# A change to a kernel

A Trainium2 kernel in Tile for eight cores. Each change is traced through the code before it is run; then its result is given, and at the end why.

## The inputs

From the reference program:

~~~python
D_MODEL = 1024
BATCH = 1
SEQ = 256
DEPTH = 1
N_MEM = 256
ML_HEADS = 4
ML_DQK = 128
ML_DV = 256
ML_CHUNK = 64
ML_CONV = 4
FX_HEADS = 8
FX_DH = 128
FX_BLOCK = 128
CA_HEADS = 4
CA_DH = 256
N_EXPERTS = 32
TOP_K = 4
D_FF = D_MODEL
SWIGLU_LIMIT = 7.0
SWIGLU_ALPHA = 1.702
EPS = 1e-5
N_BRANCH = 3
ML_QK_W = ML_HEADS * ML_DQK
ML_V_W = ML_HEADS * ML_DV
FX_W = FX_HEADS * FX_DH
CA_W = CA_HEADS * CA_DH
BRANCH_W = 1024
SPLITS = (ML_QK_W, ML_QK_W, ML_V_W, ML_HEADS, ML_HEADS, ML_V_W,
          FX_W, FX_W, FX_W, FX_HEADS, CA_W, N_BRANCH * D_MODEL)
D_IN_PROJ = 2 * ML_QK_W + 2 * ML_V_W + 2 * ML_HEADS + 3 * FX_W + FX_HEADS + CA_W + N_BRANCH * D_MODEL
kernel_name = "hybrid_mlstm_fox_memxattn_moe"
_drawn_inputs = setup_float32
def setup_float32(seed: int = 0) -> dict:
    key = jax.random.key(0)
    ks = jax.random.split(key, 24)
    f32 = jnp.float32
    nrm = lambda k, shape, s: jax.random.normal(k, shape, f32) * s
    Ld = DEPTH
    return {
        "x": nrm(ks[0], (BATCH, SEQ, D_MODEL), 1.0),
        "mem": nrm(ks[1], (BATCH, N_MEM, D_MODEL), 1.0),
        "norm_mix": 1.0 + nrm(ks[2], (Ld, D_MODEL), 0.1),
        "w_in": nrm(ks[3], (Ld, D_MODEL, D_IN_PROJ), D_MODEL ** -0.5),
        "b_ml_gates": jnp.concatenate([nrm(ks[4], (Ld, ML_HEADS), 0.1),
                                       3.0 + nrm(ks[5], (Ld, ML_HEADS), 0.5)], axis=-1),
        "conv_ml": nrm(ks[6], (Ld, ML_CONV, 2 * ML_QK_W), ML_CONV ** -0.5),
        "ml_head_norm": 1.0 + nrm(ks[7], (Ld, ML_V_W), 0.1),
        "b_fx_gate": 1.0 + nrm(ks[8], (Ld, FX_HEADS), 0.5),
        "norm_mem": 1.0 + nrm(ks[9], (Ld, D_MODEL), 0.1),
        "w_mem_kv": nrm(ks[10], (Ld, D_MODEL, 2 * CA_W), D_MODEL ** -0.5),
        "w_branch": nrm(ks[11], (Ld, N_BRANCH, BRANCH_W, D_MODEL), BRANCH_W ** -0.5),
        "w_out": nrm(ks[12], (Ld, D_MODEL, D_MODEL), D_MODEL ** -0.5),
        "norm_moe": 1.0 + nrm(ks[13], (Ld, D_MODEL), 0.1),
        "w_router": nrm(ks[14], (Ld, D_MODEL, N_EXPERTS), D_MODEL ** -0.5),
        "b_router": nrm(ks[15], (Ld, N_EXPERTS), 0.01),
        "w_exp_in": nrm(ks[16], (Ld, N_EXPERTS, D_MODEL, 2 * D_FF), D_MODEL ** -0.5),
        "b_exp_in": nrm(ks[17], (Ld, N_EXPERTS, 2 * D_FF), 0.01),
        "w_exp_out": nrm(ks[18], (Ld, N_EXPERTS, D_FF, D_MODEL), D_FF ** -0.5),
        "b_exp_out": nrm(ks[19], (Ld, N_EXPERTS, D_MODEL), 0.01),
        "norm_final": 1.0 + nrm(ks[20], (D_MODEL,), 0.1),
    }
def setup_float32(seed=0):
    import zlib
    import numpy as np
    out = dict(_drawn_inputs(seed))
    spreads = {}
    factors = {'b_exp_in': 8.0, 'b_exp_out': 8.0}
    for name, (base, spread) in spreads.items():
        noise = np.random.default_rng([zlib.crc32(name.encode()), seed]).standard_normal(out[name].shape)
        drawn = base * np.exp(spread * noise) if base else spread * noise
        out[name] = __import__('jax').numpy.asarray(drawn.astype(out[name].dtype))
    for name, factor in factors.items():
        out[name] = (out[name] * factor).astype(out[name].dtype)
    return out
def setup_inputs():
    return {k: jnp.asarray(v).astype(jnp.bfloat16) for k, v in setup_float32(0).items()}
~~~

## The kernel

This version passes the check below. Parts that the changes do not touch are left out, as marked.

~~~python
import numpy as np
from concourse import mybir
import concourse.bass as bass
BF = mybir.dt.bfloat16
F32 = mybir.dt.float32
AF = mybir.ActivationFunctionType
OP = mybir.AluOpType
AX = mybir.AxisListType
E8 = ("core_a", "core_b", "hbm")
GROUPS = [list(range(8))]
EPS = 1e-5
NEG = -1e30
CAP = 64
NEW = 21
PIN = (mybir.EngineType.PE, mybir.EngineType.Activation, mybir.EngineType.DVE)
IFENG = PIN + (mybir.EngineType.Pool,)
O_MLQ, O_MLK, O_MLV, O_MLI, O_MLF, O_MLO = 0, 512, 1024, 2048, 2052, 2056
O_FXQ, O_FXK, O_FXV, O_FXF, O_CAQ, O_G = 3080, 4104, 5128, 6152, 6160, 7184
def input_shard_spec():
    return {
        "w_exp_in": (None, E8, None, None),
        "b_exp_in": (None, E8, None),
        "w_exp_out": (None, E8, None, None),
        "b_exp_out": (None, E8, None),
        "w_branch": (None, None, None, E8),
        "w_out": (None, None, E8),
        "w_router": (None, E8, None),
    }
def _constants():
    p = np.arange(128)
    par = np.zeros((8, 12, 257))
    psel = np.zeros((8, 128, 4))
    psel[:, :, 2:4] = (p[:, None] % 16) * 2 + np.arange(2)[None, :]
    for c in range(8):
        j = c // 2
        par[c, j, 0:128] = -1.0
        par[c, 4 + c, 128:256] = -1.0
        par[c, j, 256] = 1.0
        psel[c, :, c % 2] = 1.0
    return par, psel
def kernel(tc, ins, outs):
# ... lines 42 to 50 left out
    pid_v = nc.vector.partition_id()
    pid_g = nc.gpsimd.partition_id()
    hj = pid // 2
    hj_g = pid_g // 2
    with ExitStack() as st:
        cst = st.enter_context(tc.sbuf_pool(name="cst", bufs=1))
        big = st.enter_context(tc.sbuf_pool(name="big", bufs=1))
        wk = st.enter_context(tc.sbuf_pool(name="wk", bufs=1))
# ... lines 59 to 61 left out
        def pin_order():
            last = {}
            for i_ in list(nc.cur_bb.bb.instructions):
                if i_.engine in PIN:
                    if i_.engine in last:
                        tc.add_manual_dep(i_, last[i_.engine], order_dep, reason="order")
                    last[i_.engine] = i_.name
        def ps(shape, dt=F32):
            return psp.tile(shape, dt, name="ps", tag="ps")
        def acc(i, shape, dt=F32):
            return accp.tile(shape, dt, name=f"acc{i}", tag=f"acc{i}")
        x_sb = big.tile([128, 2, 1024], BF, name="x_sb", tag="b4", bufs=7)
        nc.sync.dma_start(out=x_sb[:], in_=ins["x"][0].rearrange("(a p) d -> p a d", p=128))
        rows = cst.tile([8, 128], BF, name="rows")
        rowsb = cst.tile([2, 128], BF, name="rowsb")
        nc.vector.memset(rowsb[:], 0.0)
        rows2 = cst.tile([48, 128], BF, name="rows2")
# ... lines 79 to 81 left out
        ONES = cst.tile([128, 128], BF, name="ones")
        nc.vector.memset(ONES[:], 1.0)
        zeros = cst.tile([128, 512], BF, name="zeros")
        nc.vector.memset(zeros[:], 0.0)
        def masked(name, src, pattern, mult, cmp, fill, parts=128):
            t = cst.tile([parts, 128], BF, name=name)
            pool_seq.append(nc.gpsimd.affine_select(out=t[:], in_=src[0:parts, 0:128], pattern=pattern, compare_op=cmp, fill=fill, base=0, channel_multiplier=mult))
            return t[:]
        IDENT = masked("ident", ONES, [[1, 128]], -1, OP.is_equal, 0.0)
        late_seq, pool_seq = pool_seq, []
        CQK = masked("cqk", zeros, [[-1, 128]], 1, OP.is_ge, NEG)
        CKQ = masked("ckq", zeros, [[1, 128]], -1, OP.is_ge, NEG)
        BEFORE = masked("before", ONES, [[1, 128]], -1, OP.is_gt, 0.0)
        ONES = ONES[:]
        IOTA = cst.tile([128, 128], BF, name="iota")
        pool_seq.append(nc.gpsimd.iota(IOTA[:], pattern=[[1, 128]], base=0, channel_multiplier=0, allow_small_or_imprecise_dtypes=True))
        IOTA = IOTA[:]
        late_seq, pool_seq = pool_seq, late_seq
        w_in3 = ins["w_in"][0].rearrange("(k p) f -> p k f", p=128)
        warm = cst.tile([1, 8], F32, name="warm")
        nc.vector.memset(warm[:], 0.0)
        nc.scalar.activation(warm[:], warm[:], AF.Exp)
        g_if = cst.tile([128, 8, 16], BF, name="g_if")
        with nc.allow_non_contiguous_dma("gate columns"):
            nc.sync.dma_start(out=g_if[:, :, 0:8], in_=w_in3[:, :, O_MLI:O_MLI + 8])
            nc.sync.dma_start(out=g_if[:, :, 8:16], in_=w_in3[:, :, O_FXF:O_FXF + 8])
        def pdma(dst, src):
            pool_seq.append(nc.gpsimd.dma_start(out=dst, in_=src))
        pdma(rowsb[0:1, 0:4], ins["b_ml_gates"][0:1, 4:8])
        pdma(rowsb[0:1, 4:12], ins["b_fx_gate"][0:1, :])
        pdma(rowsb[1:2, 0:4], ins["b_ml_gates"][0:1, 0:4])
        par = cst.tile([12, 257], F32, name="par")
        loads, cost = [], []
        def load(dst, src, units):
            loads.append(nc.sync.dma_start(out=dst, in_=src))
            cost.append(units)
        half = []
        def wload(src, ncol, units=1.0):
            if ncol == 256:
                t = ew.tile([128, 8, 256], BF, name="ew", tag="ew")[:]
            elif half:
                t = half.pop()
            else:
                t2 = ew.tile([128, 2, 8, 128], BF, name="ew", tag="ew")
                half.append(t2[:, 1])
                t = t2[:, 0]
            load(t, src, units)
            return t
        def wcol(off, ncol):
            return wload(w_in3[:, :, bass.ds(off, ncol)], ncol)
# ... lines 132 to 138 left out
        m_sb = big.tile([128, 2, 1024], BF, name="m_sb", tag="b4", bufs=7)
# ... lines 140 to 142 left out
        sel = cst.tile([128, 2, 128], BF, name="sel")
        pcol = cst.tile([128, 4], F32, name="pcol")
# ... lines 145 to 153 left out
        wr = cst.tile([128, 32], BF, name="wr")
        br_b = cst.tile([128, 32], BF, name="br_b")
        gf1 = cst.tile([1, 1024], BF, name="gf1")
        b1 = cst.tile([128, 4, 128], BF, name="b1")
        nc.vector.memset(b1[:], 0.0)
        b2 = cst.tile([4, 1024], BF, name="b2")
        x_tok = cst.tile([128, 2, 128], BF, name="x_tok")
        own32 = cst.tile([128, 2, 32], BF, name="own32")
        bsel = cst.tile([128, 2, 8, CAP], BF, name="bsel")
# ... lines 163 to 165 left out
        for e in range(4):
            w1t, w2t = {}, {}
            for c in (0, 4, 1, 5, 2, 6, 3, 7):
                t = ew.tile([128, 8, 256], BF, name="ew", tag="ew")
# ... lines 170 to 172 left out
            for c in range(4):
                t = ew.tile([128, 8, 256], BF, name="ew", tag="ew")
# ... lines 175 to 178 left out
        for i in range(1, len(loads)):
# ... lines 180 to 183 left out
            if ahead >= 1.45:
                tc.add_manual_dep(loads[i].ins, loads[j].ins.name, sync_dep, reason="pace")
        eps2 = cst.tile([128, 2], F32, name="eps2")
        nc.vector.memset(eps2[:], -0.5)
        epsc = cst.tile([128, 1], F32, name="epsc")
        nc.vector.memset(epsc[:], EPS)
        onesr = cst.tile([12, 256], F32, name="onesr")
        nc.vector.memset(onesr[:], 1.0)
        pads = []
        for i in range(2):
            pad = wk.tile([128, 260], F32, name=f"pad{i}")
            nc.vector.memset(pad[:, 0:4], 0.0)
            pads.append(pad)
        mv = wk.tile([128, 2, 257], BF, name="mv")
        nc.vector.memset(mv[:, :, 256:257], 1.0)
        def rstd_pool(dst, var):
            return nc.gpsimd.tensor_tensor(out=dst, in0=var, in1=eps2[:, 0:var.shape[1]], op=OP.pow)
        rs_i = []
        def sumsq(src):
            ss = wk.tile([128, 2], F32, name="ss", bufs=2)
            j1 = wk.tile([128, 1024], BF, name="junk1", bufs=1)
            nc.scalar.activation(j1[:], src[:, 0, :], AF.Square, accum_out=ss[:, 0:1])
            nc.vector.scalar_tensor_tensor(xn[:, 1, :], src[:, 1, :], 1.0, src[:, 1, :], OP.mult, OP.mult, accum_out=ss[:, 1:2])
            var = wk.tile([128, 2], F32, name="var", bufs=2)
            nc.vector.tensor_scalar(var[:], ss[:], 1.0 / 1024, EPS, OP.mult, OP.add)
            rs = wk.tile([128, 2], F32, name="rs", bufs=2)
            rs_i.append(rstd_pool(rs[:], var[:]))
            return rs
        def scaled(src, rs, xn):
            nc.vector.tensor_scalar(xn[:, 0, :], src[:, 0, :], rs[:, 0:1], None, OP.mult)
            nc.vector.tensor_scalar(xn[:, 1, :], src[:, 1, :], rs[:, 1:2], None, OP.mult)
        def transposed(xn, gcols, hT, on_dve):
            for kk in range(2):
# ... lines 217 to 225 left out
                else:
                    for k4 in range(4):
                        k = kk * 4 + k4
                        nc.scalar.activation(hT[:, k, :], tp[:, k4].rearrange("p a t -> p (a t)"), AF.Copy, scale=gcols[:, k:k + 1])
        def projT(dst_ps, w, c0, src, n=128):
            for k in range(8):
                nc.tensor.matmul(dst_ps, lhsT=w[:, k, c0:c0 + n], rhs=src[:, k, :], start=(k == 0), stop=(k == 7))
        def proj(dst_ps, w, src, a):
            for k in range(8):
                nc.tensor.matmul(dst_ps, lhsT=src[:, k, a * 128:(a + 1) * 128], rhs=w[:, k, :], start=(k == 0), stop=(k == 7))
        def warm_pe(n, w=512):
            w_ = ps([128, 512])
            for _ in range(n):
                nc.tensor.matmul(w_[:, 0:w], lhsT=zeros[:, 0:128], rhs=zeros[:, 0:w], start=True, stop=True)
        hT = big.tile([128, 8, 256], BF, name="hT", tag="b4", bufs=7)
        memT = big.tile([128, 8, 256], BF, name="memT", tag="b4", bufs=7)
        xn = wk.tile([128, 2, 1024], BF, name="xn", bufs=1)
# ... lines 243 to 246 left out
        cols = cst.tile([128, 8], F32, name="cols")
        nc.vector.tensor_copy(cols[:], cols_ps[:])
        G_MIX = cols[:, 0:8]
        cols2 = cst.tile([128, 48], F32, name="cols2")
        G_MEM, G_MOE = cols2[:, 8:16], cols2[:, 16:24]
# ... lines 252 to 259 left out
        for h in range(2):
            pool_seq.append(nc.gpsimd.tensor_copy(bsel[:, h], IDENT[:, h * 8:h * 8 + 8].unsqueeze(2).to_broadcast([128, 8, CAP])))
        pdma(wr[:], ins["w_router"][0])
        pdma(br_b[:], ins["b_router"][0:1, :].to_broadcast([128, 32]))
# ... lines 264 to 268 left out
        xs = wk.tile([128, 2, 128], BF, name="xs", tag="fj")
# ... lines 270 to 278 left out
        colsb = cst.tile([128, 2], F32, name="colsb")
        nc.vector.tensor_copy(colsb[:], colsb_ps[:])
        zf = wk.tile([12, 256], F32, name="zf")
        nc.scalar.activation(zf[:], zf_ps[:], AF.Identity, bias=colsb[0:12, 0:1])
        na = wk.tile([12, 256], F32, name="na")
        nc.vector.scalar_tensor_tensor(na[:], zf[:], -1.0, zf[:], OP.mult, OP.min)
        zi = wk.tile([4, 256], F32, name="zi")
        nc.scalar.activation(zi[:], zi_ps[:], AF.Identity, bias=colsb[0:4, 1:2])
        ex = wk.tile([12, 256], F32, name="ex")
        nc.scalar.activation(ex[:], na[:], AF.Exp)
        ln = wk.tile([12, 256], F32, name="ln")
        nc.scalar.activation(ln[:], ex[:], AF.Ln, bias=1.0)
        nc.scalar.activation(warm[:], warm[:], AF.Exp)
        fq_ps = ps([128, 256])
        projT(fq_ps[:], w_fq, 0, hT)
        fk_ps = ps([128, 256])
        projT(fk_ps[:], w_fk, 0, hT)
        fqT = wk.tile([128, 256], BF, name="fqT")
        nc.vector.tensor_scalar(fqT[:], fq_ps[:], 128 ** -0.5, None, OP.mult)
        fkT = wk.tile([128, 256], BF, name="fkT")
        nc.vector.tensor_copy(fkT[:], fk_ps[:])
        fv = wk.tile([128, 2, 128], BF, name="fv")
# ... lines 301 to 304 left out
        ls = wk.tile([12, 256], F32, name="ls")
        nc.vector.scalar_tensor_tensor(ls[:], zf[:], 0.0, ln[:], OP.min, OP.subtract)
        Frow = wk.tile([12, 256], F32, name="Frow")
        nc.vector.tensor_tensor_scan(Frow[:], onesr[:], ls[:], 0.0, OP.mult, OP.add)
        grow = wk.tile([4, 256], F32, name="grow")
        nc.vector.tensor_tensor(out=grow[:], in0=zi[:], in1=Frow[0:4, :], op=OP.subtract)
        Mrow = wk.tile([4, 256], F32, name="Mrow")
        nc.vector.tensor_tensor_scan(Mrow[:], grow[:], grow[:], 0.0, OP.max, OP.max)
        mrow = wk.tile([4, 256], F32, name="mrow")
        pool_seq.append(nc.gpsimd.tensor_tensor(out=mrow[:], in0=Mrow[:], in1=Frow[0:4, :], op=OP.add))
        cols2_ps = ps([128, 48], BF)
        nc.tensor.transpose(cols2_ps[:], rows2[:], IDENT[0:48, 0:48])
# ... lines 317 to 321 left out
        def conv(i, tap0, eng):
            y = wk.tile([128, 256], F32, name=f"cy{i}")
            eng.tensor_scalar(y[:], pads[i][:, 1:257], cols2[:, tap0:tap0 + 1], None, OP.mult)
            for j in range(1, 4):
                eng.scalar_tensor_tensor(y[:], pads[i][:, 1 + j:257 + j], cols2[:, tap0 + j:tap0 + j + 1], y[:], OP.mult, OP.add)
            return y
        cyq = conv(0, 24, nc.vector)
# ... lines 329 to 333 left out
        FXN = par[0:12, 128:256]
# ... lines 335 to 340 left out
        def softmax_exp(s_ps, n, eng):
            nmax = wk.tile([128, 1], F32, name="nmax", bufs=4)
            nc.vector.tensor_reduce(nmax[:], s_ps, AX.X, OP.max, negate=True)
            Pt = wk.tile([128, 256], F32, name="Pt", bufs=3)
            sm = wk.tile([128, 1], F32, name="sm", bufs=4)
            nc.scalar.activation(Pt[:, 0:n], s_ps, AF.Exp, bias=nmax[:], accum_out=sm[:])
            rsm = wk.tile([128, 1], F32, name="rsm", bufs=4)
            nc.vector.reciprocal(rsm[:], sm[:])
            Pb = wk.tile([128, 256], BF, name="Pb", bufs=3)
            eng.tensor_scalar(Pb[:, 0:n], Pt[:, 0:n], rsm[:], None, OP.mult)
            return Pb
        def softmax_T(Pb, PT, a, n):
            tp = ps([128, 2, 128], BF)
            nb = n // 128
            for b in range(nb):
                nc.tensor.transpose(tp[:, b, :], Pb[:, b * 128:(b + 1) * 128], IDENT)
            nc.vector.tensor_copy(PT[:, 0:nb, a * 128:(a + 1) * 128], tp[:, 0:nb, :])
        gc_ps = acc(2, [128, 4])
        OH = par[0:4, 256:257]
# ... lines 360 to 362 left out
        W_ = acc(3, [128, 384])
        MLN = par[0:4, 0:128]
# ... lines 365 to 370 left out
        gcol = wk.tile([128, 2], F32, name="gcol")
        nc.vector.tensor_copy(gcol[:], gc_ps[:, 0:2])
        encol = wk.tile([128, 2], F32, name="encol")
        nc.scalar.activation(encol[:], gc_ps[:, 2:4], AF.Exp, scale=-1.0)
        wT = wk.tile([128, 384], F32, name="wT")
        nc.scalar.activation(wT[:, 0:256], W_[:, 0:256], AF.Exp, bias=gcol[:, 0:1])
        nc.scalar.activation(wT[:, 256:384], W_[:, 256:384], AF.Exp, bias=gcol[:, 1:2])
        ssm = wk.tile([128, 2], F32, name="ss", bufs=2)
        for a in range(2):
            jm = wk.tile([128, 1024], BF, name="junk1", bufs=1)
            nc.scalar.activation(jm[:], m_sb[:, a, :], AF.Square, accum_out=ssm[:, a:a + 1])
        cyk = conv(1, 28, nc.vector)
        def silu2(y, name):
            th = wk.tile([128, 256], F32, name="th", bufs=2)
            nc.scalar.activation(th[:], y[:], AF.Tanh, scale=0.5)
            r = wk.tile([128, 256], BF, name=name)
            nc.vector.scalar_tensor_tensor(r[:], th[:], 1.0, y[:], OP.add, OP.mult)
            return r
        for a in range(2):
# ... lines 390 to 394 left out
        fPT = wk.tile([128, 2, 256], BF, name="fPT")
# ... lines 396 to 399 left out
        tho = wk.tile([128, 256], F32, name="tho")
        nc.scalar.activation(tho[:], o_ps[:], AF.Tanh, scale=0.5)
        varm = wk.tile([128, 2], F32, name="var", bufs=2)
        nc.vector.tensor_scalar(varm[:], ssm[:], 1.0 / 1024, EPS, OP.mult, OP.add)
        rs_m = wk.tile([128, 2], F32, name="rs", bufs=2)
        pool_seq.append(rstd_pool(rs_m[:], varm[:]))
        y_fx = big.tile([128, 256], BF, name="y_fx")
        y_ca = big.tile([128, 256], BF, name="y_ca")
        y_ml = big.tile([128, 256], BF, name="y_ml")
        yall = [big.tile([128, 8, 256], BF, name=f"yall{n}", tag="b4", bufs=7) for n in range(3)]
        mall = big.tile([128, 8, 256], BF, name="mall", tag="b4", bufs=7)
        x2all = big.tile([128, 8, 194], F32, name="x2all")
        x2b = x2all[:, :, 0:128].bitcast(BF)
        ccm = tc.collective(replica_groups=GROUPS, shared_outs=[t[:] for t in yall] + [mall[:], x2all[:]], sems=5)
        cc = ccm.__enter__()
        sems = cc.sems
        def send(n, src):
            return cc.remote_dma_broadcast_einops(yall[n][:], src[:], remote_sem=sems[n], repeat="R (p k) f -> S (R p) k f", sizes={"k": 8})
# ... lines 418 to 427 left out
        ST = wk.tile([128, 384], BF, name="ST")
        nc.vector.scalar_tensor_tensor(ST[:], S_ps[:], 0.25 * 128 ** -0.5, wT[:], OP.mult, OP.mult)
        cqT = wk.tile([128, 2, 256], BF, name="cqT")
        ckT = wk.tile([128, 2, 256], BF, name="ckT")
        for d in range(2):
            p_ = ps([128, 256])
            projT(p_[:], w_cq, d * 128, hT)
            nc.scalar.activation(cqT[:, d, :], p_[:], AF.Copy, scale=1.0 / 16)
        n_ps = [acc(0, [128, 257]), acc(1, [128, 257])]
        nc.tensor.matmul(n_ps[0][:], lhsT=ST[:, 0:128], rhs=mv[:, 0, :], start=True, stop=True)
        nc.tensor.matmul(n_ps[1][:], lhsT=ST[:, 128:256], rhs=mv[:, 0, :], start=True, stop=False)
        nc.tensor.matmul(n_ps[1][:], lhsT=ST[:, 256:384], rhs=mv[:, 1, :], start=False, stop=True)
        den = wk.tile([128, 2], F32, name="den")
        rden = wk.tile([128, 2], F32, name="rden")
        hss = wk.tile([128, 2], F32, name="hss")
        for a in range(2):
            nc.vector.tensor_scalar(den[:, a:a + 1], n_ps[a][:, 256:257], -1.0, encol[:, a:a + 1], OP.mult, OP.max)
            nc.vector.tensor_tensor(out=den[:, a:a + 1], in0=den[:, a:a + 1], in1=n_ps[a][:, 256:257], op=OP.max)
        nc.vector.reciprocal(rden[:], den[:])
        for a in range(2):
            hq = wk.tile([128, 256], BF, name="hq", bufs=2)
            nc.scalar.activation(hq[:], n_ps[a][:, 0:256], AF.Square, scale=rden[:, a:a + 1], accum_out=hss[:, a:a + 1])
        hv = wk.tile([128, 2], F32, name="hv")
        nc.vector.tensor_scalar(hv[:], hss[:], 1.0 / 256, EPS, OP.mult, OP.add)
        hr = wk.tile([128, 2], F32, name="hr")
        rstd_pool(hr[:], hv[:])
        transposed(xn, G_MEM, memT, (0,))
        thg = big.tile([128, 3, 256], F32, name="thg")
        mg = wk.tile([128, 3, 256], F32, name="mg", bufs=1)
        mgT = big.tile([128, 256], BF, name="mgT")
        def gate(n):
            p_ = ps([128, 256])
            projT(p_[:], w_g[n], 0, hT)
            nc.scalar.activation(thg[:, n, :], p_[:], AF.Tanh, scale=0.5)
        def branch(n):
            p_ = ps([128, 256])
            for r in range(8):
                nc.tensor.matmul(p_[:], lhsT=w_b[n][:, r, :], rhs=yall[n][:, r, :], start=(r == 0), stop=(r == 7))
            nc.vector.scalar_tensor_tensor(mg[:, n, :], thg[:, n, :], 1.0, p_[:], OP.add, OP.mult)
            if n == 0:
                nc.vector.tensor_tensor(out=mg[:, 1, :], in0=mg[:, 1, :], in1=mg[:, 0, :], op=OP.add)
        gate(0)
        gate(1)
        yT_ps = acc(3, [128, 256])
        for a in range(2):
            hmn = wk.tile([128, 256], BF, name="hmn", bufs=2)
# ... lines 474 to 481 left out
        t1 = wk.tile([128, 256], F32, name="t1")
        nc.vector.scalar_tensor_tensor(t1[:], tho[:], 1.0, yT_ps[:], OP.add, OP.mult)
        nc.vector.tensor_scalar(y_ml[:], t1[:], cols2[:, 32:33], 0.5, OP.mult, OP.mult)
        inc0 = send(0, y_ml)
# ... lines 486 to 491 left out
        cv = wk.tile([128, 2, 128], BF, name="cv")
# ... lines 493 to 496 left out
        cc.wait_inc(sems[1], inc1, acquire=[yall[1][:]])
        branch(1)
        cPT = wk.tile([128, 2, 256], BF, name="cPT")
        for a in range(2):
            softmax_T(cPb[a], cPT, a, 256)
        cc.wait_inc(sems[0], inc0, acquire=[yall[0][:]])
# ... lines 503 to 508 left out
        cc.wait_inc(sems[2], inc2, acquire=[yall[2][:]])
# ... lines 510 to 512 left out
        IDENT8 = cst.tile([128, 128], BF, name="ident8")
        nc.vector.tensor_scalar(IDENT8[:], IDENT, 0.125, None, OP.mult)
        IDENT8 = IDENT8[:]
        xoT = wk.tile([128, 2, 128], BF, name="xoT")
# ... lines 517 to 521 left out
        wrg = cst.tile([128, 32], F32, name="wrg")
        nc.vector.tensor_scalar(wrg[:], wr[:], cols2[:, 33:34], None, OP.mult)
        warm_pe(2)
        branch(2)
        nc.vector.tensor_tensor(out=mgT[:], in0=mg[:, 2, :], in1=mg[:, 1, :], op=OP.add)
        inc = cc.remote_dma_broadcast_einops(mall[:], mgT[:], remote_sem=sems[3], repeat="R (p k) f -> S (R p) k f", sizes={"k": 8})
        cc.wait_inc(sems[3], inc, acquire=[mall[:]])
        warm_pe(9)
        mall_t = mall[:].rearrange("p r (t a) -> p r a t", a=2)
        pay = big.tile([128, 194], F32, name="pay")
# ... lines 532 to 536 left out
        x2T = wk.tile([128, 2, 128], F32, name="x2T")
        nc.vector.scalar_tensor_tensor(x2T[:], x2T_ps[:], 0.5, xoT[:], OP.mult, OP.add)
        x2o = wk.tile([128, 2, 128], F32, name="x2o")
        for a in range(2):
            x2o_ps = acc(1 + a, [128, 128])
            for r in range(8):
                nc.tensor.matmul(x2o_ps[:], lhsT=mall_t[:, r, a, :], rhs=w_o[:, r, :], start=(r == 0), stop=(r == 7))
            nc.vector.scalar_tensor_tensor(x2o[:, a, :], x2o_ps[:], 0.5, x_tok[:, a, :], OP.mult, OP.add)
            jk = wk.tile([128, 128], BF, name="jk")
            nc.scalar.activation(jk[:], x2o[:, a, :], AF.Square, accum_out=pay_f[:, a * 33 + 32:a * 33 + 33])
        lg_ps = ps([128, 2, 32])
        for a in range(2):
            nc.tensor.matmul(lg_ps[:, a, :], lhsT=x2T[:, a, :], rhs=wrg[:], start=True, stop=True, skip_group_check=True)
        nc.vector.tensor_copy(pay_b, x2o[:].rearrange("p a f -> p (a f)"))
        nc.vector.tensor_copy(pay_f.rearrange("p (a c) -> p a c", a=2)[:, :, 0:32], lg_ps[:])
        inc = cc.remote_dma_broadcast_einops(x2all[:], pay[:], remote_sem=sems[4], repeat="R p f -> S p R f")
        cc.wait_inc(sems[4], inc, acquire=[x2all[:]])
        ccm.__exit__(None, None, None)
        oacc = [acc(q, [128, 2, 256]) for q in range(4)]
        for q in range(4):
            for a in range(2):
                nc.tensor.matmul(oacc[q][:, a], lhsT=IDENT8, rhs=x2b[:, 2 * q:2 * q + 2, a * 128:(a + 1) * 128], start=(a == 0), stop=False, skip_group_check=True)
        warm_pe(6)
        L = wk.tile([128, 66], F32, name="L")
        nc.vector.tensor_reduce(L[:], x2all[:, :, 128:194].rearrange("p r c -> p c r"), AX.X, OP.add)
        L3 = L[:].rearrange("p (a c) -> p a c", a=2)
        var2 = wk.tile([128, 2], F32, name="var2")
        nc.vector.tensor_scalar(var2[:].unsqueeze(2), L3[:, :, 32:33], 1.0 / 1024, EPS, OP.mult, OP.add)
        rs2 = wk.tile([128, 2], F32, name="rs2")
        rstd_pool(rs2[:], var2[:])
        lg = wk.tile([128, 2, 32], F32, name="lg")
        ex2 = wk.tile([128, 2, 32], F32, name="ex2")
        msk = wk.tile([128, 2, 32], F32, name="msk")
        esum = wk.tile([128, 2], F32, name="esum")
        resum = wk.tile([128, 2], F32, name="resum")
        tn = big.tile([128, 2, 8, 128], BF, name="tn", tag="b4", bufs=7)
        def tn_scale(a):
            nc.vector.tensor_scalar(tn[:, a, :, :], x2b[:, :, a * 128:(a + 1) * 128], rs2[:, a:a + 1], None, OP.mult)
        for a in range(2):
            nc.vector.scalar_tensor_tensor(lg[:, a, :], L3[:, a, 0:32], rs2[:, a:a + 1], br_b[:], OP.mult, OP.add)
        top = wk.tile([128, 2, 8], F32, name="top")
        for a in range(2):
            nc.vector.max(top[:, a, :], lg[:, a, :])
        ntop = wk.tile([128, 2], F32, name="ntop")
        nc.vector.tensor_scalar(ntop[:].unsqueeze(2), top[:, :, 0:1], -1.0, None, OP.mult)
        for a in range(2):
            nc.vector.tensor_scalar(msk[:, a, :], lg[:, a, :], top[:, a, 3:4], None, OP.is_ge)
            nc.scalar.activation(ex2[:, a, :], lg[:, a, :], AF.Exp, bias=ntop[:, a:a + 1])
        own = wk.tile([128, 2, 2, 4], F32, name="own")
        nc.vector.tensor_copy(own[:, 0, :, :], msk[:, :, bass.ds(pid_v * 4, 4)])
        mskb = wk.tile([128, 2, 4], BF, name="mskb")
        nc.vector.tensor_copy(mskb[:], msk[:, :, bass.ds(pid_v * 4, 4)])
        tn_scale(0)
        pos_ps = ps([128, 3, 4])
        nc.tensor.matmul(pos_ps[:, 0, :], lhsT=BEFORE, rhs=mskb[:, 0, :], start=True, stop=True, skip_group_check=True)
        nc.tensor.matmul(pos_ps[:, 1, :], lhsT=ONES, rhs=mskb[:, 0, :], start=True, stop=False, skip_group_check=True)
        nc.tensor.matmul(pos_ps[:, 1, :], lhsT=BEFORE, rhs=mskb[:, 1, :], start=False, stop=True, skip_group_check=True)
        nc.tensor.matmul(pos_ps[:, 2, :], lhsT=ONES, rhs=mskb[:, 0, :], start=True, stop=False, skip_group_check=True)
        nc.tensor.matmul(pos_ps[:, 2, :], lhsT=ONES, rhs=mskb[:, 1, :], start=False, stop=True, skip_group_check=True)
        posm = wk.tile([128, 2, 4], F32, name="posm")
        nc.vector.scalar_tensor_tensor(posm[:], pos_ps[:, 0:2, :], 1.0, own[:, 0, :, :], OP.add, OP.mult)
        nc.vector.tensor_scalar(posm[:], posm[:], -1.0, None, OP.add)
        tn_scale(1)
        cnt = wk.tile([128, 4], F32, name="cnt")
        nc.vector.tensor_copy(cnt[:], pos_ps[:, 2, :])
        D = big.tile([128, 2, 4, CAP], BF, name="D")
        for a in range(2):
            nc.vector.tensor_tensor(out=D[:, a], in0=IOTA[:, 0:CAP].unsqueeze(1).to_broadcast([128, 4, CAP]),
                                    in1=posm[:, a, :].unsqueeze(2).to_broadcast([128, 4, CAP]), op=OP.is_equal)
        xe = big.tile([128, 8, 4 * CAP], BF, name="xe", tag="b4", bufs=7)
        for k in range(8):
            p_ = ps([128, 256])
            for a in range(2):
                nc.tensor.matmul(p_[:], lhsT=tn[:, a, k, :], rhs=D[:, a].rearrange("p e s -> p (e s)"), start=(a == 0), stop=(a == 1))
            if k % 2 == 0:
                nc.vector.tensor_scalar(xe[:, k, :], p_[:], G_MOE[:, k:k + 1], None, OP.mult)
            else:
                nc.scalar.activation(xe[:, k, :], p_[:], AF.Copy, scale=G_MOE[:, k:k + 1])
        WT = big.tile([128, 4, 256], BF, name="WT")
        for a in range(2):
            nc.vector.scalar_tensor_tensor(ex2[:, a, :], ex2[:, a, :], 1.0, msk[:, a, :], OP.mult, OP.mult, accum_out=esum[:, a:a + 1])
        nc.vector.reciprocal(resum[:], esum[:])
        ownx = wk.tile([128, 2, 4], F32, name="ownx")
        nc.vector.tensor_copy(ownx[:], ex2[:, :, bass.ds(pid_v * 4, 4)])
        nc.vector.tensor_tensor(out=own[:, 1, :, :], in0=ownx[:], in1=resum[:].unsqueeze(2).to_broadcast([128, 2, 4]), op=OP.mult)
        Wd = big.tile([128, 2, 4, 2, CAP], BF, name="Wd")
        for a in range(2):
            for h in range(2):
                nc.gpsimd.tensor_tensor(out=Wd[:, a, :, h, :], in0=D[:, a], in1=own[:, 1, a, :].unsqueeze(2).to_broadcast([128, 4, CAP]), op=OP.mult)
        cmax = wk.tile([128, 5], F32, name="cmax")
        nc.vector.tensor_reduce(cmax[:, 4:5], cnt[:], AX.X, OP.max)
        nc.vector.tensor_copy(cmax[:, 0:4], cnt[:])
        cint = wk.tile([128, 5], mybir.dt.int32, name="cint")
        nc.vector.tensor_copy(cint[:], cmax[:])
        w4b = wk.tile([128, 2, 4], BF, name="w4b")
        nc.vector.tensor_copy(w4b[:], own[:, 1])
        w4T = wk.tile([4, 256], BF, name="w4T")
        gfb = cst.tile([32, 1024], BF, name="gfb")
        def scatter_weights(e):
            p_ = ps([128, 2, 128], BF)
            for a in range(2):
                nc.tensor.transpose(p_[:, a, :], Wd[:, a, e].rearrange("p h s -> p (h s)"), IDENT)
            nc.vector.tensor_copy(WT[:, e, :], p_[:].rearrange("p a f -> p (a f)"))
        def combine_rows():
            w4T_ps = ps([4, 2, 128], BF)
            for a in range(2):
                nc.tensor.transpose(w4T_ps[:, a, :], w4b[:, a, :], IDENT)
            nc.vector.tensor_copy(w4T[:], w4T_ps[:].rearrange("p a f -> p (a f)"))
            for h in range(2):
                gb_ps = ps([32, 512])
                nc.tensor.matmul(gb_ps[:], lhsT=ONES[0:1, 0:32], rhs=gf1[:, h * 512:(h + 1) * 512], start=True, stop=True)
                (nc.vector.tensor_copy if h else nc.scalar.copy)(gfb[:, h * 512:(h + 1) * 512], gb_ps[:])
        def output_bias():
            for q in range(4):
                for a in range(2):
                    nc.tensor.matmul(oacc[q][:, a], lhsT=w4T[:, a * 128:(a + 1) * 128], rhs=b2[:, q * 256:(q + 1) * 256], start=False, stop=False, skip_group_check=True)
        SPLIT = ((0, 128), (128, 256 - CAP))
        n_most = []
        def overflow():
            pin_order()
            with tc.If(n_most[0] > CAP):
                for e in range(4):
                    n_tok = nc.values_load(cint[0:1, e:e + 1], engines=IFENG, skip_runtime_bounds_check_because="a count, only compared")
                    with tc.If(n_tok > CAP):
                        overflow_expert(e)
        def overflow_expert(e):
            NS = 256 - CAP
            Df = wk.tile([128, 2, NS], BF, name="Df", tag="Df")
            Wf = wk.tile([128, 2, NS], BF, name="Wf", tag="Wf")
            ofs = wk.tile([128, 2], F32, name="ofs", tag="ofs")
            for i, (s0_, s1_) in enumerate(SPLIT):
                nc.vector.tensor_scalar(ofs[:], posm[:, :, e], -float(CAP + s0_), None, OP.add)
                for a in range(2):
                    nc.vector.tensor_scalar(Df[:, a, s0_:s1_], IOTA[:, 0:s1_ - s0_], ofs[:, a:a + 1], None, OP.is_equal)
            for a in range(2):
                nc.vector.tensor_scalar(Wf[:, a, :], Df[:, a, :], own[:, 1, a, e:e + 1], None, OP.mult)
            WTf = []
            for i, (s0_, s1_) in enumerate(SPLIT):
                n = s1_ - s0_
                w_ = wk.tile([128, 256], BF, name=f"WTf{i}", tag=f"WTf{i}")
                p_ = ps([128, 2, 128], BF)
                for a in range(2):
                    nc.tensor.transpose(p_[0:n, a, :], Wf[:, a, s0_:s1_], IDENT)
                nc.vector.tensor_copy(w_[0:n, :], p_[0:n].rearrange("p a f -> p (a f)"))
                WTf.append(w_)
            xf = wk.tile([128, 8, NS], BF, name="xf", tag="mg")
            for k in range(8):
                p_ = ps([128, NS])
                for a in range(2):
                    nc.tensor.matmul(p_[:], lhsT=tn[:, a, k, :], rhs=Df[:, a, :], start=(a == 0), stop=(a == 1))
                nc.vector.tensor_scalar(xf[:, k, :], p_[:], G_MOE[:, k:k + 1], None, OP.mult)
            af = big.tile([128, 8, NS], BF, name="af", tag="thg")
            for ft in range(8):
                wf = wk.tile([128, 2, 8, 128], BF, name="wf", tag="xn")
                uf = ps([128, 2, NS])
                for h in range(2):
                    c0 = h * 1024 + ft * 128
                    nc.gpsimd.dma_start(out=wf[:, h], in_=wi4[e][:, :, c0:c0 + 128])
                for h in range(2):
                    nc.tensor.matmul(uf[:, h], lhsT=b1[:, e, :], rhs=IDENT[:, h * 8 + ft:h * 8 + ft + 1].to_broadcast([128, NS]), start=(h == 0), stop=False, skip_group_check=True)
                    for k in range(8):
                        nc.tensor.matmul(uf[:, h], lhsT=wf[:, h, k, :], rhs=xf[:, k, :], start=False, stop=(k == 7), skip_group_check=True)
                swiglu(uf, af[:, ft, :], [128, NS], "f")
            for dt in range(8):
                q, d0 = dt // 2, dt % 2 * 128
                wf = wk.tile([128, 2, 8, 128], BF, name="wf", tag="xn")
                nc.gpsimd.dma_start(out=wf[:, 0], in_=wo4[e][:, :, dt * 128:(dt + 1) * 128])
                for i, (s0_, s1_) in enumerate(SPLIT):
                    n = s1_ - s0_
                    yf = ps([128, 128])
                    for k in range(8):
                        nc.tensor.matmul(yf[0:n, :], lhsT=af[:, k, s0_:s1_], rhs=wf[:, 0, k, :], start=(k == 0), stop=(k == 7))
                    yb = wk.tile([128, 128], BF, name="yb", tag="yb")
                    nc.vector.tensor_scalar(yb[0:n, :], yf[0:n, :], 0.5, None, OP.mult)
                    for a in range(2):
                        nc.tensor.matmul(oacc[q][:, a, d0:d0 + 128], lhsT=WTf[i][0:n, a * 128:(a + 1) * 128], rhs=yb[0:n, :], start=False, stop=False, skip_group_check=True)
        def swiglu(u, dst, shape, tag):
            g_ = wk.tile(shape, BF, name="g_" + tag, bufs=2)
            nc.vector.tensor_scalar(g_[:], u[:, 0], 7.0, None, OP.min)
            sg = wk.tile(shape, BF, name="sg" + tag, bufs=2)
            nc.scalar.activation(sg[:], g_[:], AF.Tanh, scale=0.851)
            l_ = wk.tile(shape, BF, name="l_" + tag, bufs=2)
            nc.vector.tensor_scalar(l_[:], u[:, 1], 7.0, -7.0, OP.min, OP.max)
            gs = wk.tile(shape, BF, name="gs" + tag, bufs=2)
            nc.vector.scalar_tensor_tensor(gs[:], sg[:], 1.0, g_[:], OP.add, OP.mult)
            nc.vector.scalar_tensor_tensor(dst, l_[:], 1.0, gs[:], OP.add, OP.mult)
        part = big.tile([128, 4, 2, 256], BF, name="part", tag="b4", bufs=7)
        rcv = big.tile([128, 4, 512], BF, name="rcv", tag="b4", bufs=7)
        arrivals = ((0, 1), (1, 2), (2, 3), (3, 4))
        fall_ = big.tile([128, 2, 1024], BF, name="fall", tag="b4", bufs=7)
        fall = [fall_[:, :, q * 256:(q + 1) * 256] for q in range(4)]
        frs_all = cst.tile([128, 2, 1], F32, name="frs_all")
        incs = []
        pend = []
        for e in range(4):
            w1t, w2t = wexp[e]
            aT = []
            if e == 1:
                for a in range(2):
                    nc.vector.tensor_scalar(own32[:, a, :], IOTA[:, 0:32], pcol[:, 2 + a:3 + a], None, OP.is_equal)
            for c in range(4):
                u_ps = ps([128, 2, 2, CAP])
                nc.tensor.matmul(u_ps[:], lhsT=b1[:, e, :], rhs=bsel[:, :, 2 * c:2 * c + 2, :], start=True, stop=False, skip_group_check=True)
                for h in range(2):
                    if e == 3 and c > 1:
                        warm_pe(3, 256)
                    for f in range(2):
                        for k in range(8):
                            nc.tensor.matmul(u_ps[:, h, f, :], lhsT=w1t[c + 4 * h][:, k, f * 128:(f + 1) * 128], rhs=xe[:, k, e * CAP:(e + 1) * CAP], start=False, stop=(k == 7), skip_group_check=True)
                a_ = wk.tile([128, 2, CAP], BF, name="aT", bufs=5)
                swiglu(u_ps, a_[:], [128, 2, CAP], "")
                aT.append(a_)
                if (e, c) == (3, 3):
                    nc.scalar.activation(warm[:], warm[:], AF.Sqrt, bias=1.0)
                if c == 0 and e > 0:
                    scatter_weights(e - 1)
                if (e, c) == (3, 2):
                    scatter_weights(3)
                if (e, c) == (2, 2):
                    combine_rows()
                if (e, c) == (2, 3):
                    output_bias()
                if c == 1:
                    while pend:
                        pend.pop(0)()
            y4 = {}
            def layer2(q, ks, e=e, aT=aT, w2t=w2t, y4=y4):
                if q not in y4:
                    y4[q] = ps([128, 256])
                for k in ks:
                    for h in range(2):
                        nc.tensor.matmul(y4[q][h * 64:(h + 1) * 64, :], lhsT=aT[k][:, h, :], rhs=w2t[q][:, 2 * k + h, :], start=(k == 0), stop=(k == 3))
            if e == 1:
                overflow()
                ccm = tc.collective(replica_groups=GROUPS, shared_outs=[rcv[:], frs_all[:], fall_[:]], sems=9)
                cc = ccm.__enter__()
            for q in range(3 if e < 3 else 1):
                layer2(q, range(3))
            if e == 0:
                n_most.append(nc.values_load(cint[0:1, 4:5], engines=IFENG, skip_runtime_bounds_check_because="a count, only compared"))
            def finish(q, e=e, y4=y4):
                y_sb = wk.tile([128, 256], BF, name="y_sb", bufs=4)
                if q % 2 == 0 or (e, q) == (3, 3):
                    nc.scalar.activation(y_sb[:], y4[q][:], AF.Copy, scale=0.5)
                else:
                    nc.vector.tensor_scalar(y_sb[:], y4[q][:], 0.5, None, OP.mult)
                def scat():
                    for a in range(2):
                        nc.tensor.matmul(oacc[q][:, a], lhsT=WT[:, e, a * 128:(a + 1) * 128], rhs=y_sb[:], start=False, stop=(e == 3), skip_group_check=True)
                pend.append(scat)
            def reduce_scatter(q):
                pend.pop(0)()
                if q == 0:
                    nc.vector.tensor_copy(part[:, q], oacc[q][:])
                else:
                    nc.scalar.copy(part[:, q], oacc[q][:])
                for i, (q0, q1) in enumerate(arrivals):
                    if q + 1 == q1:
                        incs.append(cc.remote_dma_broadcast_einops(
                            rcv[:, q0:q1].rearrange("p q f -> p (q f)"), part[:, q0:q1].rearrange("p q a f -> p (q a f)"),
                            remote_sem=cc.sems[i], rearrange="R (S p) f -> S (R p) f"))
            if e < 3:
                for q in range(4):
                    layer2(q, (3,) if q in y4 else range(4))
                    finish(q)
                continue
            warm_pe(4, 256)
            layer2(0, (3,))
            finish(0)
            warm_pe(2, 256)
            layer2(1, range(4))
            finish(1)
            reduce_scatter(0)
            reduce_scatter(1)
            layer2(2, range(4))
            finish(2)
            layer2(3, range(4))
            finish(3)
            reduce_scatter(2)
            reduce_scatter(3)
        fss = wk.tile([32, 8], F32, name="fss")
        agi = []
        fg_ = wk.tile([32, 1024], BF, name="fg", tag="mg")
        for i, (q0, q1) in enumerate(arrivals):
            n = (q1 - q0) * 256
            done = [-1] * q0
            f_ps = ps([32, n])
            s_ps = ps([32, n])
            cc.wait_inc(cc.sems[i], incs[i], acquire=[rcv[:, q0:q1]])
            for q in list(range(q0, q1)) * 2:
                c0 = (q - q0) * 256
                d_ps = f_ps if len(done) < q1 else s_ps
                done.append(q)
                for a in range(2):
                    nc.tensor.matmul(d_ps[:, c0:c0 + 256], lhsT=own32[:, a, :], rhs=rcv[:, q, a * 256:(a + 1) * 256], start=(a == 0), stop=(a == 1), skip_group_check=True)
            fg = fg_[:, q0 * 256:q1 * 256]
            nc.vector.tensor_tensor(out=fg, in0=f_ps[:], in1=gfb[:, q0 * 256:q1 * 256], op=OP.mult)
            agi.append(cc.remote_dma_broadcast_einops(fall[i], fg, remote_sem=cc.sems[4 + i], repeat="R (t a) f -> S (R t) a f", sizes={"a": 2}))
            fj = wk.tile([32, 512], BF, name="fj", tag="junk1")
            nc.scalar.activation(fj[:, 0:n], s_ps[:], AF.Square, accum_out=fss[:, i:i + 1])
            if i == 1:
                nc.vector.tensor_scalar(fss[:, 4:5], fss[:, 0:1], 1.0 / 1024, EPS, OP.mult, OP.add)
            if i > 1:
                nc.vector.scalar_tensor_tensor(fss[:, 3 + i:4 + i], fss[:, i - 1:i], 1.0 / 1024, fss[:, 2 + i:3 + i], OP.mult, OP.add)
        fsd = wk.tile([32, 1], F32, name="fsd")
        nc.scalar.activation(fsd[:], fss[:, 3:4], AF.Sqrt, scale=1.0 / 1024, bias=fss[:, 6:7])
        frs = wk.tile([32, 1], F32, name="frs")
        nc.vector.reciprocal(frs[:], fsd[:])
        agi.append(cc.remote_dma_broadcast_einops(frs_all[:], frs[:], remote_sem=cc.sems[8], repeat="R (t a) f -> S (R t) a f", sizes={"a": 2}))
        fo = big.tile([128, 2, 1024], BF, name="fo", tag="b4", bufs=7)
        for i in range(5):
            cc.wait_inc(cc.sems[4 + i], agi[i], acquire=[fall[i] if i < 4 else frs_all[:]])
        ccm.__exit__(None, None, None)
        ov = out[0].rearrange("(r a) f -> r a f", a=2)
        for h in range(2):
            cols = slice(h * 512, h * 512 + 512)
            for a in range(2):
                if (h, a) == (1, 1):
                    nc.scalar.activation(fo[:, a, cols], fall_[:, a, cols], AF.Copy, scale=frs_all[:, a, :])
                else:
                    nc.vector.tensor_scalar(fo[:, a, cols], fall_[:, a, cols], frs_all[:, a, :], None, OP.mult)
                (nc.scalar if h and a else nc.sync).dma_start(out=ov[:, a, cols], in_=fo[:, a, cols])
        for a_, b_ in zip(pool_seq[1:], pool_seq[:-1]):
            tc.add_manual_dep(a_.ins, b_.ins.name, order_dep, reason="order")
        pin_order()
~~~

## The check

Each version is built for the chip and then run in the instruction-level simulator with its race detector on. The run must end, and the outputs must be finite and agree with the reference within bounds. A version can fail by a data race, a semaphore race, a deadlock, NaN or inf, wrong values, a read of memory that it has not written, or a refusal by the build. The simulator fills memory that was never written with NaN and refuses most reads of bytes that still belong to an earlier tile. Tile gives a tile its slot at its first write; tiles of one tag take their slots in the order in which the code first writes them, while other ready work may be reordered; a deadlock over slots is found when the kernel is built.

## Change 1, to the kernel above

~~~diff
--- before.py
+++ after.py
@@ -746,8 +746,6 @@
                 a_ = wk.tile([128, 2, CAP], BF, name="aT", bufs=5)
                 swiglu(u_ps, a_[:], [128, 2, CAP], "")
                 aT.append(a_)
-                if (e, c) == (3, 3):
-                    nc.scalar.activation(warm[:], warm[:], AF.Sqrt, bias=1.0)
                 if c == 0 and e > 0:
                     scatter_weights(e - 1)
                 if (e, c) == (3, 2):
@@ -833,15 +831,13 @@
             nc.vector.tensor_tensor(out=fg, in0=f_ps[:], in1=gfb[:, q0 * 256:q1 * 256], op=OP.mult)
             agi.append(cc.remote_dma_broadcast_einops(fall[i], fg, remote_sem=cc.sems[4 + i], repeat="R (t a) f -> S (R t) a f", sizes={"a": 2}))
             fj = wk.tile([32, 512], BF, name="fj", tag="junk1")
-            nc.scalar.activation(fj[:, 0:n], s_ps[:], AF.Square, accum_out=fss[:, i:i + 1])
+            nc.scalar.activation(fj[:, 0:n], s_ps[:], AF.Square, scale=1.0 / 32, accum_out=fss[:, i:i + 1])
             if i == 1:
-                nc.vector.tensor_scalar(fss[:, 4:5], fss[:, 0:1], 1.0 / 1024, EPS, OP.mult, OP.add)
+                nc.vector.tensor_scalar(fss[:, 4:5], fss[:, 0:1], EPS, None, OP.add)
             if i > 1:
-                nc.vector.scalar_tensor_tensor(fss[:, 3 + i:4 + i], fss[:, i - 1:i], 1.0 / 1024, fss[:, 2 + i:3 + i], OP.mult, OP.add)
-        fsd = wk.tile([32, 1], F32, name="fsd")
-        nc.scalar.activation(fsd[:], fss[:, 3:4], AF.Sqrt, scale=1.0 / 1024, bias=fss[:, 6:7])
+                nc.vector.tensor_tensor(out=fss[:, 3 + i:4 + i], in0=fss[:, i - 1:i], in1=fss[:, 2 + i:3 + i], op=OP.add)
         frs = wk.tile([32, 1], F32, name="frs")
-        nc.vector.reciprocal(frs[:], fsd[:])
+        nc.gpsimd.tensor_scalar(frs[:], fss[:, 3:4], fss[:, 6:7], -0.5, OP.add, OP.pow)
         agi.append(cc.remote_dma_broadcast_einops(frs_all[:], frs[:], remote_sem=cc.sems[8], repeat="R (t a) f -> S (R t) a f", sizes={"a": 2}))
         fo = big.tile([128, 2, 1024], BF, name="fo", tag="b4", bufs=7)
         for i in range(5):
~~~

### Trace

1. The diff, in order.
 - The Sqrt activation on `warm` at `(e, c) == (3, 3)` goes; it touched only the `[1, 8]` tile `warm`.
 - Square over `s_ps` gains `scale=1.0 / 32`; same PSUM source, same `fj` destination (tag `junk1`), same accumulator column `fss[:, i:i + 1]`.
 - At `i == 1`, column 4 becomes column 0 plus EPS.
 - At `i > 1`, the fused multiply-add becomes a plain DVE add of two `fss` columns.
 - Tile `fsd`, the ScalarE Sqrt and the DVE reciprocal go; `frs` is now written by `nc.gpsimd.tensor_scalar` with add then pow. No semaphore, `cc` call or index of a send changes.

2. Arithmetic of the columns. `arrivals` has four entries, so i runs 0 to 3.
 - The Trainium skill's ScalarE page gives `func(scale * in + bias)`, so the scale is inside the square: (s/32)² = s²/1024. Column i holds S_i/1024.
 - i=0: column 0 only. i=1: column 1, then column 4 = S0/1024 + EPS.
 - i=2: column 2, then `3 + i` = 5 written from `i - 1` = 1 and `2 + i` = 4: S0+S1 over 1024, plus EPS.
 - i=3: column 3, then column 6 from columns 2 and 5.
 - Final: column 3 + column 6 = all four sums over 1024 plus EPS, raised to -0.5.
 
 The old form was 1/sqrt(S3/1024 + column 6). Is 1/1024 applied twice or missed anywhere? Each sum receives it once and EPS is added once. The value is the same up to rounding.

3. Could a column be read unwritten? `fss` is `[32, 8]` and has no memset. Columns 0 to 3 are accumulator outputs, 4 to 6 are DVE outputs, and column 7 is never read. At i=3 the DVE reads 2 and 5, both from i=2 or its step. The Pool instruction reads 3 and 6, both written in the i=3 trip before it in the code. Tile tracks these writers across ACT, DVE and Pool and adds the waits. The columns are written once each, so no later write meets the Pool read.

4. Is the new operand form legal? Pool may not touch PSUM; `frs` and `fss` are `wk` tiles in SBUF, fp32, 32 partitions starting alike. The positional order is out, in, scalar1, scalar2, op0, op1, as in `nc.vector.tensor_scalar(den[:, a:a + 1], n_ps[a][:, 256:257], -1.0, encol[:, a:a + 1], OP.mult, OP.max)`, which also mixes an immediate with a `[P, 1]` pointer. Here scalar1 is a pointer and scalar2 an immediate, as in the `y_ml` line. Pow itself runs on Pool in `rstd_pool`, but through `tensor_tensor`. Whether Pool takes pow as second op of `tensor_scalar` is not settled by the printed lines, and the Trainium skill does not say. Some risk of refusal remains there.

5. Can the pow yield NaN? The base is a sum of squares plus 1e-5, always positive. A negative exponent of a positive finite number is finite. The order is (fss3 + fss6) first, then the exponent, so the base is not the exponent.

6. The neighbours on Pool. The new instruction is not in `pool_seq`, and Pool is not in `PIN`, so `pin_order` does not chain it. Could it land behind a wait it must precede? Its consumer is `agi.append(cc.remote_dma_broadcast_einops(frs_all[:], frs[:], ...sems[8]...))`, which reads `frs`, and the wait on `cc.sems[8]` uses that send's increment `agi[4]`. Waits on `sems[4]` to `sems[7]` rest on the `fall` sends, whose data is `fg` from DVE and does not need `frs`. So even a Pool queue holding an earlier wait would make no ring across cores. `rstd_pool(hr[:], hv[:])` already places Pool compute inside an open collective. The Pool predecessors `Wd` write other tiles; no partition of `fss` or `frs` was written by another Q7 core.

7. Removed parts. `warm` has no later reader, and its earlier Exp and memset stay. `fsd` had no other reader. The activation tables: Square and Copy follow Tanh with no Sqrt left; the back end places a load before any activation needing one, so a missing warm-up costs no value. No waits were tied to the removed lines by name. `wk` loses a small tile, so space shrinks; `frs` keeps its tag and first write, now by Pool. `fj` still uses `junk1` as before.

8. `frs` reaches `frs_all` by the same einops with the same 32-row source, and both final scale paths read `frs_all[:, a, :]` after the wait on `sems[8]`. Nothing there depends on which engine wrote `frs`.

9. Weighing. The values agree, dependencies go through tracked tiles, and no send or wait moved. The riskiest new access is the Pool read of `fss[:, 3:4]` and `fss[:, 6:7]`, closed by both columns being written in trip i=3 under the same tile. The residual doubt is the builder's acceptance of add-then-pow with a pointer scalar on Pool. The forecast is a pass, with a refusal as the next likeliest result.

Verdict before the run: it passes the check (chance of passing: 88 in 100).

### Result

The version was refused by the build.

~~~text
AssertionError: tensor_scalar on nc.gpsimd: op0=add and op1=pow must each be one of bypass, add, subtract, mult, max, min, is_equal, is_gt, is_ge, is_le, is_lt, the Pool engine's TENSOR_SCALAR op set (neuron-cc: NCC_IXCG966 "Instruction engine check failed (Pool)"; a bit-vector op pair is a Vector-engine-only form there, NCC_IBIR766). not_equal and the bit-vector ops run on nc.vector.tensor_scalar; divide, pow, mod and abs_max on neither engine's tensor_scalar
~~~

## Trying a fix

Step 4 named this refusal as its open risk: the `frs` line on `nc.gpsimd` has `op0=add` and `op1=pow`, and pow is outside the message's Pool TENSOR_SCALAR set. The repair must split add from pow and use the `tensor_tensor` pow of `rstd_pool`.

~~~diff
--- before.py
+++ after.py
@@ -838,5 +838,6 @@
                 nc.vector.tensor_tensor(out=fss[:, 3 + i:4 + i], in0=fss[:, i - 1:i], in1=fss[:, 2 + i:3 + i], op=OP.add)
         frs = wk.tile([32, 1], F32, name="frs")
-        nc.gpsimd.tensor_scalar(frs[:], fss[:, 3:4], fss[:, 6:7], -0.5, OP.add, OP.pow)
+        nc.vector.tensor_tensor(out=fss[:, 7:8], in0=fss[:, 3:4], in1=fss[:, 6:7], op=OP.add)
+        nc.gpsimd.tensor_tensor(out=frs[:], in0=fss[:, 7:8], in1=eps2[0:32, 0:1], op=OP.pow)
         agi.append(cc.remote_dma_broadcast_einops(frs_all[:], frs[:], remote_sem=cc.sems[8], repeat="R (t a) f -> S (R t) a f", sizes={"a": 2}))
         fo = big.tile([128, 2, 1024], BF, name="fo", tag="b4", bufs=7)
~~~

The pow now takes the form of `rstd_pool`, with the exponent from `eps2`, which holds -0.5 and stays in `cst`. Column 7 of the eight in `fss` was unused, so no space is added, and Tile orders the DVE add before the Pool read. The base is at least `EPS`, so no NaN arises. What remains is a fault hidden behind the refusal, such as one in the ordering on Pool; a pass is much likelier. Chance of passing: 92 in 100.

The patched version passed the check.

The run confirms that the patched version builds and that its values agree in the simulator; it was not run on a chip. The patch cures the fault: the refused form is gone, and the root stays off ScalarE. It gives up only the single fused Pool instruction, for one DVE add and one Pool pow. The printed code shows no other place to mend.

## Why change 1 failed

The rule comes from the message: each op of `tensor_scalar` on Pool must belong to that form's own op set, and pow is in neither engine's, so moving the line to `nc.vector` would not have helped. Before the change these lines kept clear of it: the root was a ScalarE `AF.Sqrt` followed by a DVE `reciprocal`, and the kernel's printed pow went through `tensor_tensor` in `rstd_pool`.

On a chip. The build refuses this version, so no program exists and nothing reaches a chip.

The trace in hindsight. Step 4 held the right place and stopped there; step 9 kept the doubt and still ranked a pass first, and the verdict put it at 88. The precedent quoted, `nc.vector.tensor_scalar(den[:, a:a + 1], ...)`, settles operand order on another engine and nothing about Pool's op set.

The printed code did carry a warning. The only pow in it goes through `rstd_pool`, which reads `eps2`, a whole tile of -0.5, as a tensor exponent. If `tensor_scalar` took pow, -0.5 could be an immediate and the tile would not be needed. The separate Pool instruction after `sumsq`'s DVE `tensor_scalar` is no hint by itself, since mult and add already fill both op slots there. The tile is a hint, not the rule; the op list is only in the message.

The column arithmetic of steps 2 and 3 recounts correctly, and the passing run of the patched version agrees with it.

To carry over. When a change moves an operation into another instruction form, check each op against the set that this form takes on its engine: by the message, `OP.pow` is refused in `tensor_scalar` on both Pool and the Vector engine, while the passing kernel uses it in Pool's `tensor_tensor`.
